# A change to a kernel

A Trainium2 kernel in raw Bass. Each change is traced through the code before it is run; then its result is given, and at the end why.

## The inputs

From the reference program:

~~~python
D_MODEL = 1024
BATCH = 1
SEQ = 256
DEPTH = 2
GRID_W = 64
CTX_LEN = 256
EPS = 1e-6
ROPE_THETA = 10000.0
Q_BLOCK = 128
D_MIX = D_MODEL
DA_HEADS = 4
DA_QK = 32
DA_V = 2 * DA_QK
DA_WIDTH = DA_HEADS * DA_V
DA_IN = 2 * DA_HEADS * 2 * DA_QK + DA_HEADS * DA_V
SSD_HEADS = 8
SSD_P = 64
SSD_INNER = SSD_HEADS * SSD_P
SSD_GROUPS = 2
SSD_STATE = 64
SSD_CONV = 3
SSD_CHUNK = 128
SSD_CONV_DIM = SSD_INNER + 2 * SSD_GROUPS * SSD_STATE
SSD_IN = SSD_INNER + SSD_CONV_DIM + 2 * SSD_HEADS
MLA_HEADS = 4
MLA_Q_RANK = 256
MLA_KV_RANK = 128
MLA_NOPE = 64
MLA_ROPE = 32
MLA_V = 64
MLA_WIDTH = MLA_HEADS * MLA_V
MLA_IN = MLA_Q_RANK + MLA_KV_RANK + MLA_ROPE
MLA_SCALE = (MLA_NOPE + MLA_ROPE) ** -0.5
IN_WIDTH = DA_IN + SSD_IN + MLA_IN
N_EXPERTS = 16
N_GROUPS = 4
TOP_K = 2
D_EXPERT = 512
kernel_name = 'hybrid_dit_diffattn_ssd_mla_moe'
~~~

The reference program's inputs, by name, type and shape:

~~~text
x: float32 [1, 256, 1024]
c: float32 [1, 1024]
ctx: float32 [1, 256, 1024]
c_ctx: float32 [1024]
norm_mix_g: float32 [2, 1024]
norm_ffn_g: float32 [2, 1024]
w_mod: float32 [2, 1024, 6144]
b_mod: float32 [2, 6144]
w_in: float32 [2, 1024, 2480]
w_out: float32 [2, 1024, 1024]
da_lambda: float32 [2, 4, 32]
da_subln_g: float32 [2, 64]
ssd_conv_w: float32 [2, 3, 768]
ssd_conv_b: float32 [2, 768]
ssd_dt_bias: float32 [2, 2, 8]
ssd_a_log: float32 [2, 2, 8]
ssd_d: float32 [2, 8]
ssd_norm_g: float32 [2, 512]
mla_q_norm_g: float32 [2, 256]
mla_kv_norm_g: float32 [2, 128]
mla_w_uq: float32 [2, 256, 384]
mla_w_ukv: float32 [2, 128, 512]
router_w: float32 [1024, 16]
router_bias: float32 [16]
exp_w_gate: float32 [2, 16, 1024, 512]
exp_w_up: float32 [2, 16, 1024, 512]
exp_w_down: float32 [2, 16, 512, 1024]
final_norm_g: float32 [1024]
~~~

## The kernel

This version passes the check below. Parts that the changes do not touch are left out, as marked.

~~~python
import math
from contextlib import ExitStack
import numpy as np
import concourse.bass as bass
from concourse import mybir
ALU = mybir.AluOpType
ACT = mybir.ActivationFunctionType
F32 = mybir.dt.float32
I32 = mybir.dt.int32
AX = mybir.AxisListType
P = 128
DM = 1024
# ... lines 13 to 16 left out
DEPTH = 2
GRID_W = 64
EPS = 1e-6
DA_H, DA_QK, DA_V = 4, 32, 64
# ... lines 21 to 29 left out
V_BMOD, V_GMIX, V_GFFN, V_CONVW, V_CONVB, V_QG, V_KVG, V_FING, V_SSDG, V_SUBG, V_CCTX, V_C, NVEC = (
    0, 48, 56, 64, 82, 88, 90, 91, 99, 103, 104, 112, 120)
B_DTB, B_ALOG, B_D, B_LAM, B_RB, NB = 0, 16, 32, 40, 168, 184
C_ID, C_MF, C_MB, C_ROT, C_COS, C_SIN, C_MROT, C_MCOS, C_MSIN, C_PE, C_PG, C_IOTA, C_TOK, NCONST = (
    0, 128, 256, 384, 512, 768, 1024, 1152, 1408, 1664, 1680, 1684, 1812, 1816)
RING = 4
SLOT = 4096
PER_EXPERT = 3
GROUP = 4
GATHERS = 4
# ... lines 40 to 45 stand in the diff
    c = np.zeros((P, NCONST), np.float32)
    i = np.arange(P)
    c[:, C_ID:C_ID + P] = np.eye(P)
    c[:, C_MF:C_MF + P] = i[:, None] <= i[None, :]
    c[:, C_MB:C_MB + P] = i[:, None] >= i[None, :]
    half = DA_QK // 2
    for m in range(P):
        if m % DA_QK < half:
# ... lines 54 to 75 left out
def lam_init(layer):
    return 0.8 - 0.6 * math.exp(-0.3 * layer)
def attention_units(layer):
    return [(kind, t, hh, NCTX if P * t < NCTX else T)
            for t in range(0 if layer == 0 else NCTX // P, TT) for kind in ("da", "ml") for hh in range(DA_H)]
def state_steps(layer):
    return [(0, 0, 1), (1, 1, 0), (0, 1, 2), (1, 0, 3), (0, 2, 3), (1, 3, 2)]
def chunk_place(kind, n):
    if kind == 2:
# ... lines 85 to 90 stand in the diff
    def by(self, instruction):
        instruction.then_inc(self.sem, 1)
        self.n += 1
        return self.n
def hybrid_dit_kernel(nc, consts, x, c, ctx, c_ctx, norm_mix_g, norm_ffn_g, w_mod, b_mod, w_in, w_out, da_lambda,
                      da_subln_g, ssd_conv_w, ssd_conv_b, ssd_dt_bias, ssd_a_log, ssd_d, ssd_norm_g, mla_q_norm_g,
                      mla_kv_norm_g, mla_w_uq, mla_w_ukv, router_w, router_bias, exp_w_gate, exp_w_up, exp_w_down,
                      final_norm_g, out):
    with ExitStack() as stack:
        def sb(name, *shape, dtype=F32):
            return stack.enter_context(nc.sbuf_tensor(name, list(shape), dtype))
        sems = {}
        def S(name, layer=None):
            key = name if layer is None else f"{name}_{layer}"
            if key not in sems:
                sems[key] = stack.enter_context(nc.semaphore(key))
            return sems[key]
        FIRST_T = [0, 2]
# ... lines 109 to 116 left out
        vec = sb("vec", P, DEPTH, NVEC)
# ... lines 118 to 122 left out
        wuq = sb("wuq", P, 2, DA_H * HD)
# ... lines 124 to 126 left out
        small = sb("small", P, 64)
# ... lines 128 to 138 left out
        def take(n, where=None):
            a = at[0] if where is None else where
            if where is None:
                at[0] += n
            return arena[:, a:a + n]
        xbc = take(6 * T).rearrange("p (m t) -> p m t", t=T)
        v_da = take(TT * 256).rearrange("p (t n) -> p t n", n=256)
        z = take(TT * 512).rearrange("p (t n) -> p t n", n=512)
        qk = take(4 * T).rearrange("p (m t) -> p m t", t=T)
        qm = take(4 * T).rearrange("p (h t) -> p h t", t=T)
        km = take(4 * T).rearrange("p (h t) -> p h t", t=T)
        v_ml = take(TT * 256).rearrange("p (t n) -> p t n", n=256)
        b_tok = take(TT * P).rearrange("p (t n) -> p t n", n=P)
        state = take(2 * TT * 256).rearrange("p (d t n) -> p d t n", d=2, n=256)
        tmp_at = at[0]
        ew = take(2 * 1024).rearrange("p (d h i) -> p d h i", d=2, i=P)
        xdt = take(2 * 512).rearrange("p (d n) -> p d n", d=2)
        gm = take(512).rearrange("p (d g i) -> p d g i", d=2, i=P)
        y_acc = take(512)
        y_two = take(512)
# ... lines 159 to 169 stand in the diff
        rope_tmp = take(256, tmp_at + 8 * T)
        assert tmp_at + 8 * T + 256 <= 21760
        y_tok = take(TT * DM, 0).rearrange("p (t n) -> p t n", n=DM)
        y_tok2 = take(TT * DM, TT * DM).rearrange("p (t n) -> p t n", n=DM)
        moe_at = 2 * TT * DM
        x_slots = take(GATHERS * DM, 0).rearrange("p (b n) -> p b n", b=GATHERS)
        x_t = take(2 * DM, moe_at + 2 * DM).rearrange("p (b k s) -> p b k s", b=2, s=P)
        y_slots = take(2 * DM, moe_at + 4 * DM).rearrange("p (b n) -> p b n", b=2)
        onehot = take(GROUP * TT * P, moe_at + 6 * DM).rearrange("p (b s) -> p b s", s=P)
        silu_g = take(DE, moe_at + 8 * DM)
        hid = take(DE, moe_at + 8 * DM + DE)
        hid_t = take(DE, moe_at + 9 * DM).rearrange("p (f s) -> p f s", s=P)
        u_tok = y_tok2
        vecrows = take(DEPTH * P, moe_at).rearrange("p (l n) -> p l n", l=DEPTH)
        tok = y_tok
        u_rows = [nc.dram_tensor(f"u_rows{l}", (T - P * FIRST_T[l], DM), F32, kind="Internal").ap() for l in range(DEPTH)]
        y_rows = [nc.dram_tensor(f"y_rows{l}", (2 * T, DM), F32, kind="Internal").ap() for l in range(DEPTH)]
        ps = stack.enter_context(nc.psum_tensor("ps", [P, 8, 512], F32))
# ... lines 188 to 195 left out
        after = [("in", 1, n, 0) for n in ("x", "bcv", "dtm", "qk", "z")] + [("out", 1, n, 0) for n in range(2)]
# ... lines 197 to 204 left out
        def landed_count(i):
            start = second if i >= second else 0
            return 16 * sum(2 if j in pairs else 1 for j in range(start, i + 1) if j % RING == i % RING)
# ... lines 208 to 211 left out
        units0 = len(attention_units(0))
        entry = {}
        released = {}
        filled, evacuated = S("bank_filled"), S("bank_evacuated")
        vec_loads, bcast_loads = [], []
        for l in range(DEPTH):
# ... lines 218 to 231 left out
            for a in range(2):
                vec_loads.append((vecrows[V_SUBG:V_SUBG + 1, l, 64 * a:64 * a + 64],
# ... lines 234 to 241 left out
        def alone(engine):
            engine.sem_inc(S("carriers"), 1)
        @block.tensor
        def _(pe):
# ... lines 246 to 249 left out
            def open_bank(name):
                i = len(entry)
                entry[name] = i
                if i >= 2:
                    pe.wait_ge(evacuated, i - 1)
                return ps[:, i % 2, :]
            def close_bank(last):
                last.then_inc(filled, 1)
            def read_back(name):
                pe.wait_ge(evacuated, entry[name] + 1)
            def tr(dst, src):
                n = src.shape[0]
                return nc.tensor.transpose(dst, src, ident[0:n, 0:n])
# ... lines 263 to 368 left out
            def rotate(l):
                for m in range(4):
                    read_back(f"qk{l}{m}")
                    bank = open_bank(f"qkrot{l}{m}")
                    close_bank(nc.tensor.matmul(bank[:, 0:NLAT], cst[:, C_ROT:C_ROT + P], qk[:, m, NCTX:T],
                                                start=True, stop=True))
                for hh in range(DA_H):
                    read_back(f"qm{l}{hh}")
                    bank = open_bank(f"qmrot{l}{hh}")
                    close_bank(nc.tensor.matmul(bank[0:HD, 0:NLAT], cst[0:HD, C_MROT:C_MROT + HD],
                                                qm[0:HD, hh, NCTX:T], start=True, stop=True))
                read_back(f"kr{l}")
                bank = open_bank(f"krrot{l}")
                close_bank(nc.tensor.matmul(bank[NOPE:HD, 0:NLAT],
                                            cst[NOPE:HD, C_ROT + NOPE:C_ROT + HD], km[NOPE:HD, 0, NCTX:T],
                                            start=True, stop=True))
            def scan(l):
                first = FIRST_T[l]
                pe.wait_ge(S("xbc_ready"), 6 * l + 6)
                spare(1)
                for t in range(TT):
                    bank = open_bank(f"xs{l}{t}")
                    for m in range(4):
                        last = tr(bank[:, P * m:P * m + P], xbc[:, m, P * t:P * t + P])
                    close_bank(last)
                bank = open_bank(f"btok{l}")
                for t in range(TT):
                    last = tr(bank[:, P * t:P * t + P], xbc[:, 4, P * t:P * t + P])
                close_bank(last)
                spare(1)
                pe.wait_ge(S("da_ready"), l + 1)
                bank = open_bank(f"cum{l}")
# ... lines 401 to 403 left out
                close_bank(nc.tensor.matmul(bank[:, 64:128], ones[:, :], sc[:, 2, :], start=True, stop=True))
                read_back(f"btok{l}")
                spare(2)
                for n, (d, t, _) in enumerate(state_steps(l)):
                    pe.wait_ge(S("xde_ready", l), n + 1)
                    bank = open_bank(f"state{l}{n}")
# ... lines 410 to 412 left out
                    close_bank(last)
                    spare(1)
                for i, t in enumerate(range(first, TT)):
                    for g in range(2):
                        bank = open_bank(f"cb{l}{t}{g}")
# ... lines 418 to 420 left out
                        close_bank(last)
                    for d in range(2):
# ... lines 423 to 426 left out
                        for b in range(2):
                            last = nc.tensor.matmul(ps[:, 2 + b, :], ones[:, :],
# ... lines 429 to 436 left out
                    for d in range(2):
                        pe.wait_ge(S("w_ready", l), 2 * i + d + 1)
                        for hh in range(SSD_H):
                            last = nc.tensor.matmul(ps[:, 4, 64 * hh:64 * hh + 64], ew[:, d, hh, :],
                                                    xdt[:, d, 64 * hh:64 * hh + 64], start=(d == 0 and hh == 0),
                                                    stop=(d == 1 and hh == 7), skip_group_check=True)
                        for g in range(2):
                            r = slice(64 * g, 64 * g + 64)
                            last = nc.tensor.matmul(ps[:, 5 + g, 256 * d:256 * d + 256], xbc[r, 5, P * t:P * t + P],
# ... lines 446 to 449 left out
                    spare(1)
                y_transposes(l, TT - 1, TT - first)
            def y_transposes(l, t, count):
                pe.wait_ge(S("y_normed", l), count)
                bank = open_bank(f"yT{l}{t}")
                for m in range(4):
                    last = tr(bank[:, P * m:P * m + P], y_acc[:, P * m:P * m + P])
# ... lines 457 to 469 stand in the diff
                            for m in range(2):
                                r = slice(r0 + 32 * m, r0 + 32 * m + 32)
                                last = nc.tensor.matmul(ps[:, pair + m, 0:nk], qk[r, hh // 2, P * t:P * t + P],
                                                        qk[r, 2 + hh // 2, 0:nk], start=True, stop=True)
                        else:
# ... lines 475 to 518 stand in the diff
                        name = f"mix{l}{4 * n + m}"
                        bank = open_bank(name)
                        for k in range(KT):
                            last = nc.tensor.matmul(bank[:, 0:T - c0], w[:, k, P * m:P * m + P], u[:, k, c0:T],
                                                    start=(k == 0), stop=(k == KT - 1))
                        close_bank(last)
                    free_chunk(("out", l, n, 0), name)
            def router(l):
                bank = open_bank(f"logits{l}")
                for i, t in enumerate(range(FIRST_T[l], TT)):
# ... lines 529 to 533 left out
                close_bank(last)
            def to_rows(l):
                for t in range(FIRST_T[l], TT):
                    for half in range(2):
                        bank = open_bank(f"ut{l}{t}{half}")
                        for m in range(4):
                            last = tr(bank[:, P * m:P * m + P], u[:, 4 * half + m, P * t:P * t + P])
                        close_bank(last)
            def places(l):
                tiles = range(FIRST_T[l], TT)
                pe.wait_ge(S("chosen_ready"), l + 1)
                bank = open_bank(f"places{l}")
                chosen = rt[:, 11, :, :]
                for t in tiles:
                    for t2 in range(FIRST_T[l], t):
                        nc.tensor.matmul(bank[:, NE * t:NE * t + NE], ones[:, :], chosen[:, t2, :],
                                         start=(t2 == FIRST_T[l]), stop=False)
                    nc.tensor.matmul(bank[:, NE * t:NE * t + NE], tri[0], chosen[:, t, :],
                                     start=(t == FIRST_T[l]), stop=True)
                for t in tiles:
                    last = nc.tensor.matmul(bank[:, NE * TT:NE * TT + NE], ones[:, :], chosen[:, t, :],
                                            start=(t == FIRST_T[l]), stop=(t == TT - 1))
                close_bank(last)
            def experts(l):
                base, tiles = moe_base[l], range(FIRST_T[l], TT)
# ... lines 559 to 561 left out
                with pe.Fori(0, n_more + 1) as p:
                    with pe.Fori(0, NE // GROUP) as q:
                        for j in range(GROUP):
                            for i, t in enumerate(tiles):
                                k = j * nt + i
                                pe.wait_ge(S("onehot_ready", l), p * (NE * nt) + q * (GROUP * nt) + (k + 1))
                                last = nc.tensor.matmul(ps[:, 4, 3 * j:3 * j + 3], onehot[:, k, :],
# ... lines 569 to 578 left out
                    def turn_x(q, n, half):
# ... lines 580 to 584 left out
                        for m in range(4):
                            k = 4 * half + m
                            last = tr(ps[:, 4, P * m:P * m + P], x_slots[:, n % GATHERS, P * k:P * k + P])
                        last.then_inc(S("x_turned", l), 1)
                    def project_up(q, n, kind):
# ... lines 590 to 592 left out
                        for k in range(KT):
                            last = nc.tensor.matmul(ps[:, 2 * (n % 2) + kind, :], x_t[:, n % 2, k, :], w[:, k, :],
# ... lines 595 to 681 left out
        def _(dve):
            step = Tally(S("vector_step"))
            read = Tally(evacuated)
            def link(ins):
                dve.wait_ge(step.sem, step.by(ins))
            def claim(name):
                assert read.n == entry[name], (name, read.n, entry[name])
                dve.wait_ge(filled, read.n + 1)
                return ps[:, read.n % 2, :]
            def emptied(ins):
                read.by(ins)
            def own_read():
                dve.wait_ge(read.sem, read.n)
            v = nc.vector
            tt, ts, stt = v.tensor_tensor, v.tensor_scalar, v.scalar_tensor_tensor
            def modulation(part):
                l, g, kk = part
                group = DEPTH_GROUPS * l + g
                if kk == 3:
                    dve.wait_ge(S("mod_chunk_used"), 4 * group + 4)
                    v.tensor_copy(modrow[:, :], ps[:, MOD_BANK, :]).then_inc(S("modrow_ready"), 1)
# ... lines 703 to 705 left out
                tt(mod[:, l, 16 * g:16 * g + 16, :].rearrange("p (j s) c -> p j s c", s=4),
                   ps[:, MOD_BANK, :].rearrange("p (s j r) -> p j s r", s=4, j=4)[:, :, :, 0:2],
                   vec[:, l, 16 * g:16 * g + 16].rearrange("p (j s) -> p j s", s=4).unsqueeze(3)
                   .to_broadcast([P, 4, 4, 2]), ALU.add).then_inc(S("mod_placed"), 1)
# ... lines 710 to 776 left out
            def rotate(l):
# ... lines 778 to 784 left out
                v.tensor_copy(km[NOPE:HD, 1:4, :], km[NOPE:HD, 0:1, :].to_broadcast([ROPE, 3, T])).then_inc(
                    S("roped"), 1)
            def scan(l):
                first = FIRST_T[l]
                spare(1)
                stt(sc[:, 1, :], sc[:, 0, :], -1.0, sc[:, 0, :], ALU.mult, ALU.max).then_inc(S("dt_abs"), 1)
                dve.wait_ge(S("dt_exp"), 2 * l + 1)
                ts(sc[:, 3, :], sc[:, 2, :], 1.0, None, ALU.add).then_inc(S("dt_u"), 1)
# ... lines 793 to 804 left out
                stt(sc[:, 2, 32:64].rearrange("p (t h) -> p t h", t=TT),
                    sc[:, 1, 32:64].rearrange("p (t h) -> p t h", t=TT), -1.0,
                    sc[:, 7, 8:16].unsqueeze(1).to_broadcast([P, TT, SSD_H]), ALU.mult,
                    ALU.mult).then_inc(S("da_ready"), 1)
                for t in range(TT):
                    emptied(v.tensor_copy(xbc[:, 0:4, P * t:P * t + P],
                                          claim(f"xs{l}{t}").rearrange("p (m n) -> p m n", n=P)))
                emptied(v.tensor_copy(b_tok, claim(f"btok{l}").rearrange("p (t n) -> p t n", n=P)))
                spare(1)
                bank = claim(f"cum{l}")
                emptied(v.tensor_copy(sc[:, 8:10, :], bank[:, 0:128].rearrange("p (a n) -> p a n", n=64)))
                own_read()
# ... lines 817 to 824 left out
                for n, (d, t, nxt) in enumerate(state_steps(l)):
                    bank = claim(f"state{l}{n}")
                    for g in range(2):
                        r = slice(64 * g, 64 * g + 64)
                        dec = sc[r, 4, 32 * d + 8 * t + 4 * g:32 * d + 8 * t + 4 * g + 4]
                        last = tt(state[r, d, nxt, :].rearrange("p (h n) -> p h n", n=64),
                                  state[r, d, t, :].rearrange("p (h n) -> p h n", n=64),
                                  dec.unsqueeze(2).to_broadcast([64, 4, 64]), ALU.mult)
                    link(last)
                    emptied(tt(state[:, d, nxt, :], state[:, d, nxt, :], bank[:, 0:256], ALU.add))
                    spare(1)
                    own_read()
                dve.sem_inc(S("states_done"), 1)
                for i, t in enumerate(range(first, TT)):
                    if i:
                        dve.wait_ge(S("w_ready", l), 2 * i)
                    for g in range(2):
                        bank = claim(f"cb{l}{t}{g}")
                        for d in range(2):
                            last = tt(gm[:, d, g, :], bank[:, 0:P], tri[d], ALU.mult)
                        emptied(last)
                    for d in range(2):
                        n = 2 * i + d
                        dve.wait_ge(S("rows_cast", l), n + 1)
                        for hh in range(SSD_H):
                            last = ts(ew[:, d, hh, :], ps[:, 2 + hh // 4, P * (hh % 4):P * (hh % 4) + P],
# ... lines 851 to 858 left out
                    for d, dst in ((1, y_two), (0, y_acc)):
                        last = tt(dst.rearrange("p (g h n) -> p g h n", g=2, h=4),
                                  ps[:, 5:7, 256 * d:256 * d + 256].rearrange("p g (h n) -> p g h n", h=4),
                                  sc[:, 3, 32 * d + 8 * t:32 * d + 8 * t + 8].rearrange("p (g h) -> p g h", g=2)
                                  .unsqueeze(3).to_broadcast([P, 2, 4, SSD_P]), ALU.mult)
                    link(last)
                    link(tt(y_acc, y_acc, y_two, ALU.add))
                    tt(y_acc, y_acc, ps[:, 4, :], ALU.add).then_inc(S("y_banks_read", l), 1)
# ... lines 867 to 873 left out
                    ts(y_acc, y_acc, small[:, 0:1], None, ALU.mult).then_inc(S("y_normed", l), 1)
                y_turned(l, TT - 1)
            def y_turned(l, t):
                bank = claim(f"yT{l}{t}")
                for m in range(4):
                    last = ts(u[:, 2 + m, P * t:P * t + P], bank[:, P * m:P * m + P],
                              vec[:, l, V_SSDG + m:V_SSDG + m + 1], None, ALU.mult)
                emptied(last)
            def lam(l):
                lv = bcast[:, l, B_LAM:B_LAM + 128].rearrange("p (a b n) -> p a b n", a=2, b=2)
                link(tt(o_sq[:, 0:64].rearrange("p (a n) -> p a n", a=2), lv[:, :, 0, :], lv[:, :, 1, :], ALU.mult))
                v.tensor_reduce(small[:, 4:6], o_sq[:, 0:64].rearrange("p (a n) -> p a n", a=2), AX.X,
                                ALU.add).then_inc(S("lam_sums"), 1)
                dve.wait_ge(S("lam_exp"), l + 1)
                link(tt(small[:, 8:9], small[:, 7:8], small[:, 6:7], ALU.subtract))
                link(ts(small[:, 8:9], small[:, 8:9], lam_init(l), None, ALU.subtract))
            def attention(l):
# ... lines 891 to 897 stand in the diff
                        pair = 2 + 2 * (s % 2)
                        dve.wait_ge(S("scores_done"), units0 * l + s + 1)
# ... lines 900 to 945 stand in the diff
                    bank = claim(f"{name}{l}{m}")
                    off = c0 if name == "mix" else 0
                    for s in range(c0 // NCTX, 2):
                        a = NCTX * s
                        last = stt(h[:, m, a:a + NCTX], bank[:, a - off:a - off + NCTX],
                                   mod[:, l, gate + m, s:s + 1], h[:, m, a:a + NCTX], ALU.mult, ALU.add)
                    emptied(last)
            def router(l):
                f = FIRST_T[l]
# ... lines 955 to 958 left out
                bank = claim(f"logits{l}")[:, 0:TT * NE].rearrange("p (t e) -> p t e", e=NE)[:, f:TT, :]
                emptied(v.tensor_copy(lg, bank))
                for t in range(f, TT):
                    for half in range(2):
                        emptied(v.tensor_copy(u_tok[:, t, 512 * half:512 * half + 512], claim(f"ut{l}{t}{half}")))
                dve.wait_ge(S("logits_exp"), l + 1)
                link(ts(aff, aff, 1.0, None, ALU.add))
                link(v.reciprocal(aff, aff))
                link(tt(sel, aff, bcast[:, l, B_RB:B_RB + NE].unsqueeze(1).to_broadcast([P, n, NE]), ALU.add))
# ... lines 968 to 980 left out
                link(tt(gk, gs, gb.to_broadcast([P, n, 4]), ALU.is_equal))
                link(tt(gk, gk, cst[:, C_PG:C_PG + NG].unsqueeze(1).to_broadcast([P, n, 4]), ALU.mult))
                link(v.tensor_reduce(gb, gk, AX.X, ALU.max))
                link(tt(gk, gk, gb.to_broadcast([P, n, 4]), ALU.is_equal))
                for t in range(n):
                    last = v.tensor_copy(g4(msk)[:, t], gk[:, t, :].unsqueeze(2).to_broadcast([P, NG, 4]))
                link(last)
                link(tt(sm, sel, msk, ALU.mult))
                link(ts(msk, msk, -1.0, 1e30, ALU.add, ALU.mult))
                link(tt(sm, sm, msk, ALU.add))
                for oh in (oh1, oh2):
                    link(v.tensor_reduce(w3[:, :, 0:1], sm, AX.X, ALU.max))
                    link(tt(key, sm, w3[:, :, 0:1].to_broadcast([P, n, NE]), ALU.is_equal))
                    link(tt(key, key, cst[:, C_PE:C_PE + NE].unsqueeze(1).to_broadcast([P, n, NE]), ALU.mult))
                    link(v.tensor_reduce(w3[:, :, 0:1], key, AX.X, ALU.max))
                    link(tt(oh, key, w3[:, :, 0:1].to_broadcast([P, n, NE]), ALU.is_equal))
                    if oh is oh1:
                        link(stt(sm, oh, -2e30, sm, ALU.mult, ALU.add))
# ... lines 999 to 1003 left out
                tok_id = cst[:, C_TOK + f:C_TOK + TT].unsqueeze(2).to_broadcast([P, n, NE])
                vl = vals[:, f:TT, :, :]
                tt(vl[:, :, :, 2], oh1, w3[:, :, 0:1].to_broadcast([P, n, NE]), ALU.mult)
                ts(vl[:, :, :, 0], tok_id, -float(NOWHERE + P * f), None, ALU.add)
                link(ts(key, oh2, float(T), -float(NOWHERE), ALU.mult, ALU.add))
                link(tt(vl[:, :, :, 1], key, tok_id, ALU.add))
                bank = claim(f"places{l}")
                ps_pl = bank[:, 0:TT * NE].rearrange("p (t e) -> p t e", e=NE)[:, f:TT, :]
                link(tt(pos[:, f:TT, :], ps_pl, msk, ALU.mult))
                emptied(v.tensor_reduce(small[:, 24:25], bank[:, NE * TT:NE * TT + NE], AX.X, ALU.max))
                link(ts(pos[:, f:TT, :], pos[:, f:TT, :], -1.0, None, ALU.add))
                own_read()
                link(ts(small[:, 25:26], small[:, 24:25], float(P), None, ALU.is_gt))
                for k in range(2, n):
                    link(stt(small[:, 25:26], small[:, 24:25], float(k * P), small[:, 25:26], ALU.is_gt, ALU.add))
                v.tensor_copy(passes[:, l:l + 1], small[:, 25:26]).then_inc(S("passes_ready"), 1)
            def experts(l):
                tiles = range(FIRST_T[l], TT)
# ... lines 1022 to 1024 left out
                dve.sem_inc(S("y_scaled", l), 1)
                n_more = v.value_load(passes[0:1, l:l + 1], min_val=0, max_val=TT - 1)
                with dve.Fori(0, n_more + 1) as p:
                    dve.wait_ge(S("scatters_ended", l), p * (NE + 1) + 1)
                    alone(dve)
                    with dve.Fori(0, NE // GROUP) as q:
                        for j in range(GROUP):
                            for i, t in enumerate(tiles):
                                ts(onehot[:, j * nt + i, :], iota, pos[:, t, bass.ds(q * GROUP + j, 1)], None,
                                   ALU.is_equal).then_inc(S("onehot_ready", l), 1)
                        dve.wait_ge(S("lists_summed", l), p * (NE // GROUP) + q + 1)
                        sums = ps[:, 4, 0:3 * GROUP].rearrange("p (j c) -> p j c", c=3)
                        here = bass.ds(q * GROUP, GROUP)
                        ts(row_in[:, here], sums[:, :, 0], float(NOWHERE), None, ALU.add)
                        ts(row_out[:, here], sums[:, :, 1], float(NOWHERE), None, ALU.add)
                        v.tensor_copy(gate_list[:, here], sums[:, :, 2]).then_inc(S("lists_ready", l), 1)
                    ts(pos[:, FIRST_T[l]:TT, :], pos[:, FIRST_T[l]:TT, :], -float(P), None,
                       ALU.add).then_inc(S("pos_moved", l), 1)
                    dve.wait_ge(S("pos_moved", l), p + 1)
                    def hidden(q, n):
                        dve.wait_ge(S("silu_done", l), p * NE + q * GROUP + (n + 1))
                        dve.wait_ge(S("up_done", l), p * NE + q * GROUP + (n + 1))
                        tt(hid, silu_g, ps[:, 2 * (n % 2) + 1, :], ALU.mult).then_inc(S("hid_ready", l), 1)
                    def scale(q, n):
                        dve.wait_ge(S("down_done", l), p * NE + q * GROUP + (n + 1))
                        dve.wait_ge(S("scatters_ended", l), p * (NE + 1) + q * GROUP + (n + 1))
                        ts(y_slots[:, n % 2, :].rearrange("p (b n) -> p b n", b=2), ps[:, 6:8, :],
# ... lines 1052 to 1066 left out
            v.memset(small[:, 20:21], EPS)
            link(v.memset(cond[:, :, :], 0.0))
            emptied(v.tensor_copy(vec[:, :, :], claim("vecs")[:, 0:2 * P].rearrange("p (l n) -> p l n", l=2)
                                  [:, :, 0:NVEC]))
            own_read()
            dve.wait_ge(S("cond_exp"), 1)
            link(ts(small[:, 32:48], small[:, 32:48], 1.0, None, ALU.add))
            link(v.reciprocal(small[:, 32:48], small[:, 32:48]))
            tt(cond[:, :, 0:2].rearrange("p k c -> p c k"), vec[:, 0, V_CCTX:V_CCTX + 16].rearrange(
                "p (c k) -> p c k", c=2), small[:, 32:48].rearrange("p (c k) -> p c k", c=2),
               ALU.mult).then_inc(S("cond_ready"), 1)
            for t in range(TT):
                for half in range(2):
                    emptied(v.tensor_copy(h[:, 4 * half:4 * half + 4, P * t:P * t + P],
                                          claim(f"h{t}{half}").rearrange("p (m n) -> p m n", n=P)))
            dve.wait_ge(S("bcast_landed"), 16 * n_bcast_dmas)
            for l in range(DEPTH):
                norm(f"{l}mix", 0)
                if l == 0:
                    spare(5)
                project(l)
                latents_up(l)
# ... lines 1089 to 1095 stand in the diff
                own_read()
                experts(l)
                residual(l, "y", 40)
            norm("final", NCTX)
            for t in (2, 3):
                for half in range(2):
                    emptied(v.tensor_copy(tok[:, t, 512 * half:512 * half + 512], claim(f"out{t}{half}")))
        @block.scalar
        def _(act):
            a = nc.scalar.activation
            step = Tally(S("scalar_step"))
            def link(ins):
                act.wait_ge(step.sem, step.by(ins))
            def wait_evac(name):
                act.wait_ge(evacuated, entry[name] + 1)
            def rsqrt(dst, src, sem, scale=1.0, bias=0.0):
                link(a(dst, src, ACT.Ln, scale=scale, bias=bias))
                a(dst, dst, ACT.Exp, scale=-0.5).then_inc(sem, 1)
            def norm(name, c0, last_entry, gains, shifts):
# ... lines 1115 to 1118 left out
                rsqrt(rstd[:, c0:T], rstd[:, c0:T], S("rstd_ready"))
                if gains is not None:
                    act.wait_ge(S("gain_ready"), gains[0])
                for k in range(KT):
                    act.wait_ge(S("u_scaled"), eights[name] + k + 1)
                    if gains is None:
                        a(u[:, k, c0:T], u[:, k, c0:T], ACT.Identity,
                          scale=vec[:, 0, V_FING + k:V_FING + k + 1]).then_inc(S("u_ready"), 1)
# ... lines 1127 to 1131 left out
            def project(l):
                for m in range(6):
                    act.wait_ge(filled, entry[f"xbc{l}{m}"] + 1)
                    a(xbc[:, m, :], ps[:, entry[f"xbc{l}{m}"] % 2, :], ACT.Identity,
                      scale=vec[:, l, V_CONVW + 6 + m:V_CONVW + 7 + m],
                      bias=vec[:, l, V_CONVB + m:V_CONVB + m + 1]).then_inc(S("conv_mid"), 1)
# ... lines 1138 to 1144 left out
                a(z[:, FIRST_T[l]:TT, :], z[:, FIRST_T[l]:TT, :], ACT.Silu).then_inc(S("z_ready"), 1)
                c0 = P * FIRST_T[l]
                wait_evac(f"cqms{l}")
                rsqrt(r_lat[:, 0, c0:T], r_lat[:, 0, c0:T], S("r_lat_ready"))
                wait_evac(f"ckvms{l}")
                rsqrt(r_lat[:, 1, :], r_lat[:, 1, :], S("r_lat_ready"))
            def scan(l):
                act.wait_ge(S("dt_abs"), l + 1)
                a(sc[:, 2, :], sc[:, 1, :], ACT.Exp, scale=-1.0).then_inc(S("dt_exp"), 1)
                link(a(sc[:, 7, 0:16], bcast[:, l, B_ALOG:B_ALOG + 16], ACT.Exp))
# ... lines 1155 to 1157 left out
                a(sc[:, 3, :], sc[:, 8, :], ACT.Exp)
                a(sc[:, 4, :], sc[:, 9, :], ACT.Exp)
                a(sc[:, 5, :], sc[:, 10, :], ACT.Exp).then_inc(S("decays_ready"), 1)
                for i in range(TT - FIRST_T[l]):
                    for d in range(2):
                        act.wait_ge(S("decay_clamped", l), 2 * i + d + 1)
                        a(ew[:, d, :, :], ew[:, d, :, :], ACT.Exp).then_inc(S("decay_exp", l), 1)
                    act.wait_ge(S("y_gated", l), i + 1)
                    link(a(y_two, y_acc, ACT.Square, accum_out=small[:, 1:2]))
                    rsqrt(small[:, 0:1], small[:, 1:2], S("y_squared", l), 1.0 / SSD_INNER, small[:, 20:21])
            def attention(l):
                units = attention_units(l)
# ... lines 1170 to 1210 stand in the diff
                lg, aff = rt[:, 0, f:TT, :], rt[:, 1, f:TT, :]
                a(aff, lg, ACT.Exp, scale=-1.0).then_inc(S("logits_exp"), 1)
                for t in range(f, TT - 1):
                    wait_evac(f"ut{l}{t}1")
                    act.dma_start(u_rows[l][P * (t - f):P * (t - f) + P, :], u_tok[:, t, :]).then_inc(S("u_stored", l), 16)
                act.wait_ge(S("passes_ready"), l + 1)
                n_more = nc.scalar.value_load(passes[0:1, l:l + 1], min_val=0, max_val=TT - 1)
                with act.Fori(0, n_more + 1) as p:
                    def copy_x(q, n, half):
                        act.wait_ge(S("x_turned", l), p * (2 * NE) + q * (2 * GROUP) + (2 * n + half + 1))
                        nc.scalar.copy(x_t[:, n % 2, 4 * half:4 * half + 4, :],
                                       ps[:, 4, :].rearrange("p (k s) -> p k s", s=P)).then_inc(S("x_t_ready", l), 1)
                    def silu(q, n):
                        act.wait_ge(S("gate_done", l), p * NE + q * GROUP + (n + 1))
                        a(silu_g, ps[:, 2 * (n % 2), :], ACT.Silu).then_inc(S("silu_done", l), 1)
                    def copy_hidden(q, n):
                        act.wait_ge(S("hid_turned", l), p * NE + q * GROUP + (n + 1))
                        nc.scalar.copy(hid_t, ps[:, 5, :].rearrange("p (f s) -> p f s", s=P)).then_inc(
# ... lines 1229 to 1264 left out
            a(small[:, 32:48], vec[:, 0, V_CCTX:V_CCTX + 16], ACT.Exp, scale=-1.0).then_inc(S("cond_exp"), 1)
            gain_count = {(0, 0): 1, (0, 1): 2, (1, 0): 3, (1, 1): 4}
            for l in range(DEPTH):
# ... lines 1268 to 1273 left out
                norm(f"{l}ffn", P * FIRST_T[l], f"mix{l}7", (gain_count[(l, 1)], gain[:, l, 1]), mod[:, l, 24:32, :])
# ... lines 1275 to 1277 left out
        def _(pool):
            g = nc.gpsimd
            def hb(ap):
                return ap.unsqueeze(2).to_broadcast([P, SSD_H, SSD_P])
            def xs(t):
                return xbc[:, 0:4, P * t:P * t + P].rearrange("p m (a n) -> p m a n", a=2)
            def xb(ap):
                return ap.rearrange("p (m a) -> p m a", a=2).unsqueeze(3).to_broadcast([P, 4, 2, SSD_P])
            def experts(l):
                pool.sem_inc(S("scatters_ended", l), 1)
                pool.wait_ge(evacuated, entry[f"ut{l}{TT - 1}1"] + 1)
                g.dma_start(u_rows[l][P * (TT - 1 - FIRST_T[l]):P * (TT - FIRST_T[l]), :],
# ... lines 1290 to 1292 left out
                pool.wait_ge(S("u_stored", l), 16 * (TT - FIRST_T[l] - 1))
                pool.wait_ge(S("scattered", l), 16)
                with pool.Fori(0, n_more + 1) as p:
                    def gather(q, n):
# ... lines 1297 to 1305 left out
                        g.indirect_dma_start(x_slots[:, n % GATHERS, :], None, u_rows[l],
                                             bass.IndirectOffsetOnAxis(ap=row_in_now[:, k:k + 1], axis=0),
                                             bounds_check=P * (TT - FIRST_T[l]) - 1, oob_is_err=False).then_inc(
                            S(f"gathered{n % GATHERS}", l), 16)
                    def scatter(q, n):
# ... lines 1311 to 1317 left out
                        pool.sem_inc(S("scatters_ended", l), 1)
# ... lines 1319 to 1332 left out
                    pool.sem_inc(S("scatters_ended", l), 1)
                pool.sem_inc(S("all_scattered", l), 1)
            for l in range(DEPTH):
                first = FIRST_T[l]
                pool.wait_ge(S("to_end_ready"), l + 1)
                for n, (d, t, _) in enumerate(state_steps(l)):
                    if n >= 2:
                        pool.wait_ge(filled, entry[f"state{l}{n - 2}"] + 1)
# ... lines 1341 to 1343 left out
                for i, t in enumerate(range(first, TT)):
# ... lines 1345 to 1350 left out
                    for d in range(2):
                        if i == 0:
                            pool.wait_ge(filled, entry[f"state{l}{len(state_steps(l)) - 1}"] + 1)
# ... lines 1354 to 1359 left out
                    pool.wait_ge(evacuated, entry[f"cb{l}{t}1"] + 1)
                    for d in range(2):
                        pool.wait_ge(S("decay_exp", l), 2 * i + d + 1)
                        for gg in range(2):
                            part = ew[:, d, 4 * gg:4 * gg + 4, :]
# ... lines 1365 to 1369 left out
        def _(sp):
# ... lines 1371 to 1438 left out
            for t in (2, 3):
                for half in range(2):
                    sp.wait_ge(evacuated, entry[f"out{t}{half}"] + 1)
# ... lines 1442 to 1462 left out
~~~

## The check

Each version is built for the chip and then run in the instruction-level simulator with its race detector on. The run must end, and the outputs must be finite and agree with the reference within bounds. A version can fail by a data race, a semaphore race, a deadlock, NaN or inf, wrong values, a read of memory that it has not written, or a refusal by the build. The simulator fills memory that was never written with NaN and refuses most reads of bytes that still belong to an earlier tile.

## Change 1, to the kernel above

~~~diff
--- before.py
+++ after.py
@@ -40,6 +40,7 @@
 MOD_BANK = 7
 DEPTH_GROUPS = 3
 MOD_PARTS = [(l, g, kk) for l in range(DEPTH) for g in range(DEPTH_GROUPS) for kk in range(5)]
+LAG_OUT, LAG_NORM, LAG_TURN, LAG_PLACE = 7, 8, 9, 10
 STEPS = NE // GROUP - 1
 NOWHERE = 4096
 def shape_constants():
@@ -85,6 +86,9 @@
         return PER_EXPERT * n + 4 if n < NE - 1 else PER_EXPERT * NE - 1
     return kind if n == 0 else PER_EXPERT * n - 1 + kind
 CHUNK_AT = {chunk_place(kind, n): (kind, n) for kind in range(3) for n in range(NE)}
+def head_part(s, lag):
+    g, rest = divmod(s - lag, DA_H)
+    return g if rest == 0 and g >= 0 else None
 class Tally:
     def __init__(self, sem):
         self.sem, self.n = sem, 0
@@ -159,11 +163,11 @@
         y_skip = take(512)
         sc = take(64 * 12).rearrange("p (k n) -> p k n", n=64)
         assert at[0] <= 21760, at[0]
-        probs = take(2048, tmp_at).rearrange("p (b m k) -> p b m k", b=2, m=2)
-        probs_t = take(1024, tmp_at + 2048).rearrange("p (b k q) -> p b k q", b=2, q=P)
-        stats = take(4 * 64, tmp_at + 3072).rearrange("p (s u m) -> p s u m", s=4, m=2)
-        o_sb = take(512, tmp_at + 3328).rearrange("p (k n) -> p k n", n=256)
-        o_sq = take(256, tmp_at + 3840)
+        probs = take(3072, tmp_at).rearrange("p (b m k) -> p b m k", b=3, m=2)
+        probs_t = take(1024, tmp_at + 3072).rearrange("p (b k q) -> p b k q", b=2, q=P)
+        stats = take(4 * 64, tmp_at + 4096).rearrange("p (s u m) -> p s u m", s=4, m=2)
+        o_sb = take(512, tmp_at + 4352).rearrange("p (k n) -> p k n", n=256)
+        o_sq = take(256, tmp_at + 4864)
         latent = take(3 * T, tmp_at).rearrange("p (m t) -> p m t", t=T)
         latent_sq = take(3 * T, tmp_at + 3 * T).rearrange("p (m t) -> p m t", t=T)
         r_lat = take(2 * T, tmp_at + 6 * T).rearrange("p (m t) -> p m t", t=T)
@@ -457,13 +461,14 @@
                 close_bank(last)
             def attention(l):
                 units = attention_units(l)
+                before, groups_before = units0 * l, units0 // DA_H * l
                 pe.wait_ge(S("roped"), l + 1)
-                groups = 0
-                for s in range(len(units) + 2):
+                pe.wait_ge(evacuated, len(entry))
+                for s in range(len(units) - DA_H + LAG_TURN + 1):
                     if s < len(units):
                         kind, t, hh, nk = units[s]
                         if s >= 2:
-                            pe.wait_ge(S("exp_done"), units0 * l + s - 1)
+                            pe.wait_ge(S("exp_done"), before + s - 1)
                         pair = 2 + 2 * (s % 2)
                         if kind == "da":
                             r0 = 64 * (hh % 2)
@@ -475,44 +480,43 @@
                             last = nc.tensor.matmul(ps[:, pair, 0:nk], qm[0:HD, hh, P * t:P * t + P],
                                                     km[0:HD, hh, 0:nk], start=True, stop=True)
                         last.then_inc(S("scores_done"), 1)
-                    if 1 <= s <= len(units):
-                        n = s - 1
+                    n = s - 2
+                    if 0 <= n < len(units):
                         kind, t, hh, nk = units[n]
                         if kind == "da":
-                            pe.wait_ge(S("mixed"), units0 // 2 * l + sum(1 for x in units[:n + 1] if x[0] == "da"))
+                            pe.wait_ge(S("mixed"), before // 2 + sum(1 for x in units[:n + 1] if x[0] == "da"))
                         else:
-                            pe.wait_ge(S("exp_done"), units0 * l + n + 1)
+                            pe.wait_ge(S("exp_done"), before + n + 1)
                         if n >= 2:
-                            pe.wait_ge(S("probs_t_ready"), units0 * l + n - 1)
+                            pe.wait_ge(S("probs_t_ready"), before + n - 1)
                         for k in range(nk // P):
-                            last = tr(ps[:, 6 + n % 2, P * k:P * k + P], probs[:, n % 2, 0, P * k:P * k + P])
+                            last = tr(ps[:, 6 + n % 2, P * k:P * k + P], probs[:, n % 3, 0, P * k:P * k + P])
                         last.then_inc(S("probs_turned"), 1)
-                    if s >= 2:
-                        n = s - 2
+                    n = s - 3
+                    if 0 <= n < len(units):
                         kind, t, hh, nk = units[n]
-                        if hh == 0:
-                            o_bank = open_bank(f"o{kind}{l}{t}")
-                        pe.wait_ge(S("probs_t_ready"), units0 * l + n + 1)
+                        g = n // DA_H
+                        if hh == 0 and g >= 2:
+                            pe.wait_ge(S("o_ready"), groups_before + g - 1)
+                        pe.wait_ge(S("probs_t_ready"), before + n + 1)
                         v = v_da if kind == "da" else v_ml
                         for k in range(nk // P):
-                            last = nc.tensor.matmul(o_bank[:, 64 * hh:64 * hh + 64], probs_t[:, n % 2, k, :],
+                            last = nc.tensor.matmul(ps[:, g % 2, 64 * hh:64 * hh + 64], probs_t[:, n % 2, k, :],
                                                     v[:, k, 64 * hh:64 * hh + 64], start=(k == 0),
                                                     stop=(k == nk // P - 1))
-                        if hh == DA_H - 1:
-                            close_bank(last)
-                            groups += 1
-                            head_out(l, kind, t, groups)
-                        else:
-                            last.then_inc(S("heads_done"), 1)
-            def head_out(l, kind, t, count):
-                pe.wait_ge(S("o_ready"), units0 // 4 * l + count)
-                bank = open_bank(f"oT{kind}{l}{t}")
-                for m in range(2):
-                    last = tr(bank[:, P * m:P * m + P], o_sb[:, kind == "ml", P * m:P * m + P])
-                close_bank(last)
+                        last.then_inc(S("heads_done"), 1)
+                    g = head_part(s, LAG_TURN)
+                    if g is not None:
+                        pe.wait_ge(S("o_ready"), groups_before + g + 1)
+                        if g >= 2:
+                            pe.wait_ge(S("o_placed"), groups_before + g - 1)
+                        for m in range(2):
+                            last = tr(ps[:, g % 2, 256 + P * m:256 + P * m + P],
+                                      o_sb[:, units[DA_H * g][0] == "ml", P * m:P * m + P])
+                        last.then_inc(S("o_turned"), 1)
             def out_projection(l):
                 c0 = P * FIRST_T[l]
-                pe.wait_ge(evacuated, len(entry))
+                pe.wait_ge(S("o_placed"), (units0 * l + len(attention_units(l))) // DA_H)
                 for n in range(2):
                     w = wait_chunk(("out", l, n, 0)).rearrange("p (k n) -> p k n", n=512)
                     for m in range(4):
@@ -891,7 +895,7 @@
                 units = attention_units(l)
                 mx, nb, rs, rr = (stats[:, s] for s in range(4))
                 lam(l)
-                for s in range(len(units) + 1):
+                for s in range(len(units) - DA_H + LAG_PLACE + 1):
                     if s < len(units):
                         kind, t, hh, nk = units[s]
                         nm = 2 if kind == "da" else 1
@@ -900,46 +904,51 @@
                         link(v.tensor_reduce(mx[:, s, 0:nm], ps[:, pair:pair + nm, 0:nk], AX.X, ALU.max))
                         ts(nb[:, s, 0:nm], mx[:, s, 0:nm], -(DA_SCALE if kind == "da" else MLA_SCALE), None,
                            ALU.mult).then_inc(S("max_ready"), 1)
-                    if s >= 1:
-                        n = s - 1
+                    n = s - 1
+                    if 0 <= n < len(units):
                         kind, t, hh, nk = units[n]
                         dve.wait_ge(S("exp_done"), units0 * l + n + 1)
                         if kind == "da":
                             link(v.reciprocal(rr[:, n, :], rs[:, n, :]))
                             link(tt(rr[:, n, 1:2], rr[:, n, 1:2], small[:, 8:9], ALU.mult))
-                            link(ts(probs[:, n % 2, 1, 0:nk], probs[:, n % 2, 1, 0:nk], rr[:, n, 1:2], None, ALU.mult))
-                            stt(probs[:, n % 2, 0, 0:nk], probs[:, n % 2, 0, 0:nk], rr[:, n, 0:1],
-                                probs[:, n % 2, 1, 0:nk], ALU.mult, ALU.add).then_inc(S("mixed"), 1)
+                            link(ts(probs[:, n % 3, 1, 0:nk], probs[:, n % 3, 1, 0:nk], rr[:, n, 1:2], None, ALU.mult))
+                            stt(probs[:, n % 3, 0, 0:nk], probs[:, n % 3, 0, 0:nk], rr[:, n, 0:1],
+                                probs[:, n % 3, 1, 0:nk], ALU.mult, ALU.add).then_inc(S("mixed"), 1)
                         else:
                             link(v.reciprocal(rr[:, n, 0:1], rs[:, n, 0:1]))
-                        if n % 4 == 0 and n >= 4:
-                            head_out(l, n - 4)
-                head_out(l, len(units) - 4)
-            def head_out(l, n0):
-                kind, t, _, _ = attention_units(l)[n0]
-                bank = claim(f"o{kind}{l}{t}")[:, 0:256].rearrange("p (h n) -> p h n", n=DA_V)
+                    for lag, part in ((LAG_OUT, take_out), (LAG_NORM, norm_out), (LAG_PLACE, place_out)):
+                        g = head_part(s, lag)
+                        if g is not None and DA_H * g < len(units):
+                            part(l, g)
+            def take_out(l, g):
+                kind = attention_units(l)[DA_H * g][0]
+                dve.wait_ge(S("heads_done"), units0 * l + DA_H * (g + 1))
+                bank = ps[:, g % 2, 0:256].rearrange("p (h n) -> p h n", n=DA_V)
                 ob = o_sb[:, int(kind == "ml"), :].rearrange("p (h n) -> p h n", n=DA_V)
                 if kind == "ml":
-                    emptied(tt(ob, bank, stats[:, 3, n0:n0 + 4, 0:1].to_broadcast([P, DA_H, DA_V]), ALU.mult))
-                    own_read()
-                    dve.sem_inc(S("o_ready"), 1)
+                    tt(ob, bank, stats[:, 3, DA_H * g:DA_H * g + 4, 0:1].to_broadcast([P, DA_H, DA_V]),
+                       ALU.mult).then_inc(S("o_ready"), 1)
                 else:
-                    emptied(v.tensor_copy(ob, bank))
-                    own_read()
+                    link(v.tensor_copy(ob, bank))
                     sq = o_sq.rearrange("p (h n) -> p h n", n=DA_V)
                     link(tt(sq, ob, ob, ALU.mult))
                     v.tensor_reduce(small[:, 12:16], sq, AX.X, ALU.add).then_inc(S("o_squared"), 1)
+            def norm_out(l, g):
+                kind, t, _, _ = attention_units(l)[DA_H * g]
+                if kind == "da":
+                    ob = o_sb[:, 0, :].rearrange("p (h n) -> p h n", n=DA_V)
                     dve.wait_ge(S("o_rstd"), units0 // 8 * l + t - FIRST_T[l] + 1)
                     tt(ob, ob, small[:, 12:16].unsqueeze(2).to_broadcast([P, DA_H, DA_V]),
                        ALU.mult).then_inc(S("o_ready"), 1)
-                bank = claim(f"oT{kind}{l}{t}")
-                for m in range(2):
-                    if kind == "da":
-                        last = ts(u[:, m, P * t:P * t + P], bank[:, P * m:P * m + P], vec[:, l, V_SUBG:V_SUBG + 1],
-                                  1.0 - lam_init(l), ALU.mult, ALU.mult)
-                    else:
-                        last = v.tensor_copy(u[:, 6 + m, P * t:P * t + P], bank[:, P * m:P * m + P])
-                emptied(last)
+            def place_out(l, g):
+                kind, t, _, _ = attention_units(l)[DA_H * g]
+                dve.wait_ge(S("o_turned"), units0 // DA_H * l + g + 1)
+                bank = ps[:, g % 2, 256:512].rearrange("p (m n) -> p m n", n=P)
+                if kind == "da":
+                    ts(u[:, 0:2, P * t:P * t + P], bank, vec[:, l, V_SUBG:V_SUBG + 1], 1.0 - lam_init(l), ALU.mult,
+                       ALU.mult).then_inc(S("o_placed"), 1)
+                else:
+                    v.tensor_copy(u[:, 6:8, P * t:P * t + P], bank).then_inc(S("o_placed"), 1)
             def residual(l, name, gate):
                 c0 = P * FIRST_T[l]
                 for m in range(KT):
@@ -1089,7 +1098,6 @@
                 rotate(l)
                 scan(l)
                 attention(l)
-                own_read()
                 residual(l, "mix", 16)
                 norm(f"{l}ffn", P * FIRST_T[l])
                 router(l)
@@ -1170,41 +1178,32 @@
                 mx, nb, rs, rr = (stats[:, s] for s in range(4))
                 act.wait_ge(S("lam_sums"), l + 1)
                 a(small[:, 6:8], small[:, 4:6], ACT.Exp).then_inc(S("lam_exp"), 1)
-                for s in range(len(units) + 1):
+                for s in range(len(units) - DA_H + LAG_OUT + 1):
                     if s < len(units):
                         kind, t, hh, nk = units[s]
                         nm = 2 if kind == "da" else 1
                         act.wait_ge(S("max_ready"), units0 * l + s + 1)
-                        if s >= 2:
-                            act.wait_ge(S("probs_turned"), units0 * l + s - 1)
+                        if s >= 3:
+                            act.wait_ge(S("probs_turned"), units0 * l + s - 2)
                         for m in range(nm):
-                            last = a(probs[:, s % 2, m, 0:nk], ps[:, 2 + 2 * (s % 2) + m, 0:nk], ACT.Exp,
+                            last = a(probs[:, s % 3, m, 0:nk], ps[:, 2 + 2 * (s % 2) + m, 0:nk], ACT.Exp,
                                      scale=DA_SCALE if kind == "da" else MLA_SCALE, bias=nb[:, s, m:m + 1],
                                      accum_out=rs[:, s, m:m + 1])
                         last.then_inc(S("exp_done"), 1)
-                    if s >= 1:
-                        n = s - 1
+                    n = s - 2
+                    if 0 <= n < len(units):
                         nk = units[n][3]
                         act.wait_ge(S("probs_turned"), units0 * l + n + 1)
                         if n >= 2:
-                            wait_heads(l, n - 2)
+                            act.wait_ge(S("heads_done"), units0 * l + n - 1)
                         nc.scalar.copy(probs_t[:, n % 2, 0:nk // P, :],
                                        ps[:, 6 + n % 2, 0:nk].rearrange("p (k q) -> p k q", q=P)).then_inc(
                             S("probs_t_ready"), 1)
-                        if n % 4 == 0 and n >= 4:
-                            head_rstd(l, n - 4)
-                head_rstd(l, len(units) - 4)
-            def head_rstd(l, n0):
-                kind, t, _, _ = attention_units(l)[n0]
-                if kind == "da":
-                    act.wait_ge(S("o_squared"), units0 // 8 * l + t - FIRST_T[l] + 1)
-                    rsqrt(small[:, 12:16], small[:, 12:16], S("o_rstd"), 1.0 / DA_V, small[:, 20:21])
-            def wait_heads(l, n):
-                kind, t, hh, _ = attention_units(l)[n]
-                if hh == DA_H - 1:
-                    act.wait_ge(filled, entry[f"o{kind}{l}{t}"] + 1)
-                else:
-                    act.wait_ge(S("heads_done"), 3 * units0 // 4 * l + 3 * (n // 4) + hh + 1)
+                    g = head_part(s, LAG_OUT)
+                    if g is not None and units[DA_H * g][0] == "da":
+                        t = units[DA_H * g][1]
+                        act.wait_ge(S("o_squared"), units0 // 8 * l + t - FIRST_T[l] + 1)
+                        rsqrt(small[:, 12:16], small[:, 12:16], S("o_rstd"), 1.0 / DA_V, small[:, 20:21])
             def experts(l):
                 f = FIRST_T[l]
                 wait_evac(f"logits{l}")
~~~

### Trace

1. The hunks in order.
- Constants: lags 7, 8, 9, 10 and `head_part`.
- Arena: `probs` grows to three slots; `probs_t`, `stats`, `o_sb`, `o_sq` move up by 1024.
- PE `attention`: transposes at n=s-2, PV at n=s-3 into bank `g % 2` columns 0-255, output transposes into columns 256-511 of that bank. Semaphores `heads_done`, `o_ready`, `o_turned`, `o_placed`.
- PE `out_projection`: waits on `o_placed`.
- DVE `attention`: `take_out`, `norm_out`, `place_out` replace `head_out`.
- DVE main: `own_read()` removed before the mix residual.
- ACT `attention`: probs slot s%3, copies at n=s-2, rsqrt at LAG_OUT.

2. Arena. T=512 and TT=4 give tmp_at = 3072+1024+2048+2048+2048+2048+1024+512+2048 = 15872. The scan buffers sit at offsets `ew` 0-2048, `xdt` to 3072, `gm` to 3584, `y_acc` to 4096, `y_two` to 4608, `y_skip` to 5120, `sc` to 5888, which reaches 21760. The new buffers are `probs` 0-3072, `probs_t` to 4096, `stats` to 4352, `o_sb` to 4864, `o_sq` to 5120. The shapes fit: 3·2·512=3072, 2·4·128=1024, 4·32·2=256. Nothing reaches `sc`.

3. Is `y_two`, `y_skip` or `rope_tmp` (4096-4352) still live under the moved buffers? `rope_tmp` was already under `y_two`, so scan lies between. ACT's Square into `y_two` is linked before the rsqrt that signals `y_squared`. The DVE's wait for it is in left-out lines, but its `small[:, 0:1]` read consumes that result before `y_normed`. PE transposes y only after `y_normed`, and DVE claims yT before `lam` writes `o_sq`. The last `y_skip` read is also in left-out lines; the printed flow places it before the norm. No printed line writes these bytes through `y_two`, `y_skip` or `rope_tmp` during attention.

4. Loop ends. Layer 0 has 32 units, layer 1 has 16. PE runs s=0..37: PV of unit 31 at s=34, turn of group 7 at 4·7+9=37. DVE runs to 38: `place_out` 7 at 38. ACT runs to 35: copy of 31 at 33, rsqrt test of group 7 at 35. For layer 1 the ends are 21, 22 and 19, which match groups of four. `DA_H * g < len(units)` guards the DVE tails. `out_projection` waits for 32/4=8, then (32+16)/4=12, equal to the increments made.

5. Slots. ACT writes `probs[s%3]` after `probs_turned` ≥ s-2, so units up to s-3 are turned, including the slot's last owner. `probs_t[n%2]` waits `heads_done` ≥ n-1, meaning PV through n-2. Banks 6+n%2 wait for copy n-2. Score pairs wait for exp s-2. `o_sb[:,0]` is rewritten by `take_out(g+2)` at DVE s=4g+15, after `place_out(g)` waited for `o_turned`. These are all ordered.

6. Can the lags deadlock? PE s needs exp of s-2 and mixed of s-2 (DVE s-1), and DVE s-1 needs only scores s-1. `take_out` at s=4g+7 needs PV of unit 4g+3, PE s=4g+6. ACT's rsqrt at 4g+7 needs `take_out` at DVE 4g+7. Turn at PE 4g+9 needs DVE 4g+8, which needs scores 4g+8. Every dependence points to an earlier place, so no cycle exists.

7. Bank bookkeeping. `pe.wait_ge(evacuated, len(entry))` empties banks 0 and 1 before attention. Neither PE nor DVE enters o/oT names any more, so `read.n == entry[name]` still agrees for the printed claims. The removed `own_read` guarded no buffer that the mix residual reads except through its own claim.

8. Has-written bits: each head's PV group and each transpose finishes its run of instructions before the next begins on PE, so no open accumulation is cleared by another in the bank. The operands of `place_out`, one PSUM tensor with an SBUF scalar into SBUF, are legal.

9. Who may touch bank g%2 while `place_out(g)` reads it? The reader is `bank = ps[:, g % 2, 256:512]`, at DVE s=4g+10. The next writer of that bank is PV of group g+2, whose first unit is 4g+8, at PE s=4g+11. Its guard is `pe.wait_ge(S("o_ready"), groups_before + g - 1)`; for group 2 this is `o_ready` ≥ 1, reached when group 0 left for `o_sb`. That says nothing of `o_placed`. The `o_placed` wait stands only in front of the transposes: group 2's at s=17, after all its PV at s=11..14.

10. Does another wait order them? For g=0, PE s=11:
- Scores 11 wait exp_done ≥ 10, unit 9, needing only DVE s=9.
- The transposes of unit 9 wait for `mixed` = 6, the `stt` at DVE s=10, which is issued before `place_out(0)` in that same trip.
- PV of unit 8 waits `probs_t_ready` ≥ 9, ACT's s=10 copy, after exp 10, after the max at the start of DVE s=10.

None of these follows `place_out(0)`. For g=1 (place at DVE 14, PV unit 12 at PE 15) the transposes wait only on exp 13, so the gap is also open. The columns differ, 0-63 against 256-511, so no bytes are shared.

11. Do disjoint columns save it? The Trainium skill's PSUM page says collisions go by bank and quadrant, not by address: TensorE writing while VectorE reads disjoint columns of one bank raises the error. Both accesses span all 128 partitions of bank 0. By typical durations the DVE read may often end first, since ACT's two exps and a copy precede the PV; nothing enforces that.

12. Weighing: slots, counts, loop ends and aliases close; one fault remains, the PV of group g+2 against `place_out(g)` in one bank. It repeats in both layers. Whether it shows depends on the bank check ignoring byte disjointness, so some chance of passing remains. The forecast is an unordered PSUM bank conflict.

Verdict before the run: it fails with a data race (chance of passing: 36 in 100).

### Result

The version failed with a data race.

~~~text
PsumBankConflict: PSUM bank conflict (core 0): PE WRITE(ps) and the earlier DVE READ(ps) both use PSUM bank 0, partitions 0-31, and nothing orders them: the earlier instruction is DVE instruction #331 and engine PE is only synchronized with DVE instructions through #330.
Prior Instruction I-4306 : DVE TensorScalarPtr wait:S[o_turned]>=1 out=[dt.float32@u_set:[[4096, 128], [512, 2], [1, 128]]] in=[dt.float32@ps_set+256:[[4096, 128], [1, 256]], dt.float32@vec_set+103:[[240, 128], [1, 1]], 0.7999999999999999] op0=AluOpType.mult reverse0=False op1=AluOpType.mult reverse1=False apply_transpose=False is_tensor_scalar_addr=False is_scalar_tensor_tensor=False is_tensor_tensor_scan=False negate_second_output=False  update:S[o_placed]++1
Current Instruction I-983 :  PE Matmult wait:S[probs_t_ready]>=9 out=[dt.float32@ps_set:[[4096, 128], [1, 64]]] in=[dt.float32@arena_set+3072:[[21760, 128], [1, 64]], dt.float32@arena_set+18944:[[21760, 128], [1, 128]]] start_tensor_calc=True stop_tensor_calc=False tile_size=(128, 128) tile_position=(0, 0) 
~~~

## Trying a fix

Step 9 found this fault. The earlier DVE TensorScalarPtr, updating `o_placed` after `o_turned`>=1, is `place_out(0)` reading bank 0. The PE Matmult waiting `probs_t_ready`>=9 is the PV of unit 8, group 2. The repair must put `o_placed` before that group's first PV.

~~~diff
--- before.py
+++ after.py
@@ -498,5 +498,5 @@
                         g = n // DA_H
                         if hh == 0 and g >= 2:
-                            pe.wait_ge(S("o_ready"), groups_before + g - 1)
+                            pe.wait_ge(S("o_placed"), groups_before + g - 1)
                         pe.wait_ge(S("probs_t_ready"), before + n + 1)
                         v = v_da if kind == "da" else v_ml
~~~

Group g's first PV, at PE s=4g+3, now waits for `place_out(g-2)`, at DVE s=4g+2. That needs scores 4g+2 and the turn at PE s=4g+1, both earlier, so no cycle arises. The old `o_ready` count was already awaited by that turn. The next `o_placed` increment follows a later turn, so the count is safe in both layers. The remaining risk is a fault hidden behind this one, perhaps in left-out lines; passing is likelier. Chance of passing: 85 in 100.

The patched version passed the check.

The pass confirms that an `o_placed` wait before each group's first PV closes the conflict in the simulator; the patched version was not run on a chip. The patch cures the fault and keeps the lags. It gives up the overlap of `place_out(g-2)` with the PV of group g in their shared bank. The `o_placed` wait before the transposes is now redundant and was left in.

## Why change 1 failed

The deciding rule, in the message and on the Trainium skill's PSUM page alike, goes by bank and partitions, not bytes. `o_ready` speaks for columns 0-255 only, and columns 256-511 may still be unread. The old kernel took both uses through `open_bank`, whose `evacuated` wait covered each read.

On a chip a TensorE write overlapping a VectorE read there raises `PSUM_COLLISION` even at disjoint columns; whether these two overlap in time is not run.

The trace in hindsight. The forecast was right. Step 9 decided it, step 10 showed that no other wait orders the pair, and step 11 applied the bank rule.

One false statement is in step 6: "DVE s-1 needs only scores s-1". That trip also waits for `exp_done` of unit s-2, and in some trips for `heads_done`, `o_rstd` or `o_turned`. The "earlier place" of that step holds only if position within a trip counts, since ACT's rsqrt and the `take_out` it needs share s=4g+7. The conclusion survives, as the patched version ends. Step 10 is inexact where it says that for g=1 the transposes wait only on exp 13: they also wait for `probs_t_ready` of unit 11, ACT's s=13 copy. That copy does not follow `place_out(1)` either, so the gap stays open.

The result settles the doubt in step 12: the check reports the pair although their bytes are disjoint. Step 9 is inexact where it says that `o_ready` ≥ 1 is reached when group 0 left for `o_sb`: group 0 is a `da` group, so `norm_out` signals it one trip after the copy, still before `place_out(0)`. Step 3 rested partly on left-out lines; the pass of the patched version shows no fault there in the simulator.

To carry over. When a change places two regions with separate readers in one PSUM bank on the same quadrants, check that every PE write there is ordered after the earlier reads of either region, because the conflict goes by bank and quadrant.
